# A change to a kernel

A Trainium2 kernel in Tile for eight cores. Each change is traced through the code before it is run; then its result is given, and at the end why.

## The inputs

From the reference program:

~~~python
D_MODEL = 2048
BATCH = 1
SEQ = 256
DEPTH = 1
CHUNK = 64
Q_BLOCK = 128
ATTN_WIDTH = D_MODEL // 2
ATTN_HEAD_DIM = 128
ATTN_HEADS = ATTN_WIDTH // ATTN_HEAD_DIM
CONV_CH = D_MODEL // 4
DW_CONV_LEN = 31
LRU_WIDTH = D_MODEL // 4
LRU_BLOCKS = 4
LRU_BLOCK_DIM = LRU_WIDTH // LRU_BLOCKS
LRU_CONV_LEN = 4
LRU_C = 8.0
MIX_WIDTH = ATTN_WIDTH + CONV_CH + LRU_WIDTH
IN_COLS = 3 * ATTN_WIDTH + 2 * CONV_CH + 2 * LRU_WIDTH
SPLITS = [ATTN_WIDTH, 2 * ATTN_WIDTH, 3 * ATTN_WIDTH,
          3 * ATTN_WIDTH + CONV_CH, 3 * ATTN_WIDTH + 2 * CONV_CH,
          3 * ATTN_WIDTH + 2 * CONV_CH + LRU_WIDTH]
D_FF = -(-8 * D_MODEL // (3 * 256)) * 256
EPS = 1e-6
kernel_name = "hybrid_stickbreak_conformer_rglru_block"
_first_inputs = setup_float32
_narrow_inputs = setup_float32
~~~

The reference program's inputs, by name, type and shape, before any split over the cores:

~~~text
x: bfloat16 [1, 256, 2048]
w_in: bfloat16 [1, 2048, 5120]
w_out: bfloat16 [1, 2048, 2048]
g_pre_mix: bfloat16 [1, 2048]
g_post_mix: bfloat16 [1, 2048]
g_pre_ffn: bfloat16 [1, 2048]
g_post_ffn: bfloat16 [1, 2048]
g_attn_grp: bfloat16 [1, 1024]
g_conv_grp: bfloat16 [1, 512]
g_lru_grp: bfloat16 [1, 512]
dw_conv_w: bfloat16 [1, 31, 512]
dw_conv_b: bfloat16 [1, 512]
conv_ln_g: bfloat16 [1, 512]
conv_ln_b: bfloat16 [1, 512]
lru_conv_w: bfloat16 [1, 4, 512]
lru_conv_b: bfloat16 [1, 512]
lru_w_a: bfloat16 [1, 4, 128, 128]
lru_b_a: bfloat16 [1, 512]
lru_w_i: bfloat16 [1, 4, 128, 128]
lru_b_i: bfloat16 [1, 512]
lru_lambda: bfloat16 [1, 512]
w_gate: bfloat16 [1, 2048, 5632]
w_up: bfloat16 [1, 2048, 5632]
w_down: bfloat16 [1, 5632, 2048]
~~~

## The kernel

This version passes the check below.

~~~python
import contextlib
import numpy as np
import ml_dtypes
import concourse.bass as bass
from concourse import mybir
BF = mybir.dt.bfloat16
F32 = mybir.dt.float32
AF = mybir.ActivationFunctionType
OP = mybir.AluOpType
ET = mybir.EngineType
AX = mybir.AxisListType
CORES = ("core_a", "core_b", "hbm")
ALL = [list(range(8))]
EPS = 1e-6
def input_shard_spec():
    return {
        "w_gate": (None, None, CORES),
        "w_up": (None, None, CORES),
        "w_down": (None, CORES, None),
        "w_out": (None, None, CORES),
    }
def _consts():
    p = np.arange(128)
    negtri = -(p[:, None] >= p[None, :]).astype(np.float32)
    negmask = np.where(p[:, None] >= p[None, :], -1e30, 0.0)
    early = np.concatenate([negtri, negmask, 0 * negmask, negmask], axis=1)
    big = np.zeros((128, 136))
    big[p, (p % 16) * 8 + 7] = 1.0
    esel = np.zeros((128, 128))
    for cb in range(8):
        esel[cb, :] = (p % 8 == cb)
    late = np.concatenate([esel, big], axis=1)
    return early.astype(ml_dtypes.bfloat16), late.astype(ml_dtypes.bfloat16)
def _consts32():
    p = np.arange(128)
    grp = (p[:, None] // 8 == p[None, :] // 8).astype(np.float32)
    selc = np.zeros((16, 256), np.float32)
    selc[0:8:2, 0:128] = 1.0 / 512
    selc[1:8:2, 128:256] = 1.0 / 512
    return grp, selc
def kernel(tc, ins, outs):
    nc = tc.nc
    V, S, G, PE = nc.vector, nc.scalar, nc.gpsimd, nc.tensor
    x = ins["x"]
    out = outs[0]
    iddram = nc.inline_tensor(np.eye(128).astype(ml_dtypes.bfloat16), name="kc_id")
    c_early, c_late = _consts()
    c_grp, c_selc = _consts32()
    edram = nc.inline_tensor(c_early, name="kc_early")
    ldram = nc.inline_tensor(c_late, name="kc_late")
    gdram = nc.inline_tensor(c_grp, name="kc_grp")
    sdram = nc.inline_tensor(c_selc, name="kc_selc")
    rdram = nc.inline_tensor(np.repeat((np.arange(8) >= 4).astype(np.float32)[:, None], 128, 1), name="kc_role")
    def after(d, *earlier):
        for e in earlier:
            tc.add_manual_dep(d.ins, e.ins.name,
                              mybir.DependencyInfo(mybir.DependencyClass.Sync, mybir.DependencyReason.DATA), reason="dma order")
        return d
    with tc.sbuf_pool(name="per", bufs=1) as per, tc.psum_pool(name="misc", bufs=1) as misc, \
            tc.manual_schedule(engines={ET.PE, ET.Activation, ET.DVE, ET.SP}):
        def T(shape, dt, name):
            return per.tile(shape, dt, name=name)
        def MM(shape, dt, name):
            return misc.tile(shape, dt, name=name, tag="mm", bufs=2)
        def small(name, w=1, dt=F32):
            return T([128, w], dt, name)
        early = contextlib.ExitStack()
        e1 = early.enter_context(tc.sbuf_pool(name="e1", bufs=1))
        def E1(shape, dt, name):
            return e1.tile(shape, dt, name=name)
        S.preload_act_table_set("natural_log_exp_and_others")
        zt = T([128, 512], BF, "zt")
        V.memset(zt[:], 0.0)
        ones32_t = T([128, 128], F32, "ones32")
        V.memset(ones32_t[:], 1.0)
        ones32 = ones32_t[:]
        negones32_t = E1([128, 128], F32, "negones32")
        V.memset(negones32_t[:], -1.0)
        ones_t = T([128, 128], BF, "ones")
        V.memset(ones_t[:], 1.0)
        ones = ones_t[:]
        onehot = T([128, 2, 128], BF, "onehot")
        V.memset(onehot[:], 0.0)
        V.memset(onehot[:, 0, 0:1], 1.0)
        V.memset(onehot[:, 1, 1:2], 1.0)
        xa = [(T, E1)[h]([128, 2048], BF, f"xa{h}") for h in range(2)]
        xd = []
        ident_t = T([128, 128], BF, "ident")
        ident = ident_t[:]
        prm = T([16, 128], BF, "prm")
        prt = T([36, 128], BF, "prt")
        prb = T([27, 128], BF, "prb")
        for c in range(2):
            for h in range(2):
                xd.append(nc.sync.dma_start(out=xa[h][:, c * 1024:(c + 1) * 1024], in_=x[0, h * 128:(h + 1) * 128, c * 1024:(c + 1) * 1024]))
        nc.scalar.dma_start(out=ident, in_=iddram[:, :])
        nc.scalar.dma_start(out=prm[:], in_=ins["g_pre_mix"][0].rearrange("(k p) -> k p", p=128))
        pid = nc.partition_id()
        blk = pid & 3
        flag = T([128, 1], F32, "flag")
        nc.scalar.dma_start(out=flag[:], in_=rdram[bass.ds(pid, 1), :].rearrange("a (p b) -> (a p) b", b=1))
        nc.scalar.dma_start(out=prt[0:31, :], in_=ins["dw_conv_w"][0, :, bass.ds(blk * 128, 128)])
        nc.scalar.dma_start(out=prt[31:35, :], in_=ins["lru_conv_w"][0, :, bass.ds(blk * 128, 128)])
        nc.scalar.dma_start(out=prt[35:36, :], in_=ins["lru_lambda"][:, bass.ds(blk * 128, 128)])
        col512 = ["g_conv_grp", "g_lru_grp", "dw_conv_b", "lru_conv_b", "conv_ln_g", "conv_ln_b", "lru_b_a", "lru_b_i"]
        for i, n in ((2, "dw_conv_b"), (3, "lru_conv_b"), (6, "lru_b_a"), (7, "lru_b_i")):
            G.dma_start(out=prb[1 + i:2 + i, :], in_=ins[n][:, bass.ds(blk * 128, 128)])
        G.dma_start(out=prb[11:27, :], in_=ins["g_pre_ffn"][0].rearrange("(k p) -> k p", p=128))
        for i, n in ((4, "conv_ln_g"), (5, "conv_ln_b"), (0, "g_conv_grp"), (1, "g_lru_grp")):
            G.dma_start(out=prb[1 + i:2 + i, :], in_=ins[n][:, bass.ds(blk * 128, 128)])
        G.dma_start(out=prb[0:1, :], in_=ins["g_attn_grp"][:, bass.ds(pid * 128, 128)])
        G.dma_start(out=prb[9:11, :], in_=ins["g_pre_ffn"][0, bass.ds(pid * 256, 256)].rearrange("(k p) -> k p", p=128))
        wai = T([128, 2, 128], BF, "wai")
        cbe = E1([128, 512], BF, "cbe")
        cbl = T([128, 264], BF, "cbl")
        grp_t = T([128, 128], F32, "grp")
        selc = T([128, 256], F32, "selc")
        G.memset(selc[:], 0.0)
        grp = grp_t[:]
        negtri, mask3 = cbe[:, 0:128], cbe[:, 128:512]
        esel, big = cbl[:, 0:128], cbl[:, 128:264]
        win = E1([128, 16, 640], BF, "win")
        wi = ins["w_in"]
        ca = 3072 + (pid & 4) * 256 + blk * 128
        cols = [ca, ca + 512, pid * 128, 1024 + pid * 128, 2048 + pid * 128]
        wind = []
        for n, (i, k0, k1) in enumerate(((0, 0, 8), (1, 0, 8), (0, 8, 16), (1, 8, 16), (2, 0, 8), (2, 8, 16), (3, 0, 16), (4, 0, 16))):
            d = nc.sync.dma_start(out=win[:, k0:k1, i * 128:(i + 1) * 128],
                                  in_=wi[0, k0 * 128:k1 * 128, bass.ds(cols[i], 128)].rearrange("(k p) c -> p k c", p=128))
            if n:
                after(d, xd[2] if n == 1 else xd[3] if n == 2 else wind[n - 3])
            if n == 6:
                nc.sync.dma_start(out=wai[:, 0, :], in_=ins["lru_w_a"][0, bass.ds(blk, 1)].rearrange("n i o -> (n i) o"))
                nc.sync.dma_start(out=wai[:, 1, :], in_=ins["lru_w_i"][0, bass.ds(blk, 1)].rearrange("n i o -> (n i) o"))
                nc.sync.dma_start(out=cbe[:], in_=edram[:, :])
                nc.sync.dma_start(out=selc[0:16, :], in_=sdram[:, :])
            wind.append(d)
        epst = small("epst")
        V.memset(epst[:], EPS)
        def rs(dst, src, n):
            S.activation(dst, src, AF.Ln, scale=1.0 / n, bias=epst[:])
            S.activation(dst, dst, AF.Exp, scale=-0.5)
        lnrow = T([2, 256], F32, "lnrow")
        lnall = T([128, 256], F32, "lnall")
        G.memset(lnall[:], 0.0)
        payf = [T([128, 130], F32, f"pay{h}") for h in range(2)]
        pay = [t[:].bitcast(BF) for t in payf]
        rcvf = [T([128, 8, 130], F32, f"rcv{h}") for h in range(2)]
        rcv = [t[:].bitcast(BF) for t in rcvf]
        pay2f = [T([128, 131], F32, f"pay2{h}") for h in range(2)]
        pay2 = [t[:].bitcast(BF) for t in pay2f]
        rcv2f = [T([128, 8, 131], F32, f"rcv2{h}") for h in range(2)]
        rcv2 = [t[:].bitcast(BF) for t in rcv2f]
        pay3f = [T([128, 129], F32, f"pay3{h}") for h in range(2)]
        pay3 = [t[:].bitcast(BF) for t in pay3f]
        own3f = [T([128, 129], F32, f"own3{h}") for h in range(2)]
        own3 = [t[:].bitcast(BF) for t in own3f]
        PW = ((1024, 1024), (1024, 768, 256))
        srow = [T([1, 128], F32, f"srow{h}") for h in range(2)]
        srall = [T([128, 128], F32, f"srall{h}") for h in range(2)]
        for t in srall:
            G.memset(t[:], 0.0)
        fall = [T([128, 8, 256], BF, f"fall{h}") for h in range(2)]
        def xchg(stream, items):
            with tc.collective(replica_groups=ALL, shared_outs=[o for o, _, _ in items], sems=len(items), stream=stream) as cc:
                todo = []
                for sem, (o, i, kw) in zip(cc.sems, items):
                    inc = cc.remote_dma_broadcast_einops(o, i, remote_sem=sem, **kw)
                    todo.append((sem, inc, o))
                for sem, inc, o in todo:
                    cc.wait_inc(sem, inc, acquire=[o])
        uT = E1([128, 16, 256], BF, "uT")
        xgT = T([128, 16, 256], BF, "xgT")
        ss = small("ss", 2)
        rx = small("rx", 2)
        prmT = T([128, 16], F32, "prmT")
        prtT = T([128, 36], F32, "prtT")
        prbT = T([128, 27], F32, "prbT")
        wo = T([128, 16, 256], BF, "wo")
        xcol = [E1([128, 256], BF, f"xcol{h}") for h in range(2)]
        xown = [T([128, 256], BF, f"xown{h}") for h in range(2)]
        gpm = T([128, 256], BF, "gpm")
        gpf = T([128, 256], BF, "gpf")
        wgu = T([128, 16, 1408], BF, "wgu")
        wd = T([128, 6, 2048], BF, "wd")
        G.memset(wd[64:128, 5, :], 0.0)
        wq = []
        def wload(d, *gate):
            after(d, *([wq[-3]] if len(wq) >= 3 else []), *gate)
            wq.append(d)
        def wgu_piece(i, *gate):
            q, g = divmod(i, 2)
            wload(nc.sync.dma_start(out=wgu[:, 2 * q:2 * q + 2, g * 704:(g + 1) * 704],
                                    in_=ins[("w_gate", "w_up")[g]][0, q * 256:(q + 1) * 256].rearrange("(k p) c -> p k c", p=128)), *gate)
        with early, tc.psum_pool(name="ps1", bufs=1) as ps1:
            flb = ps1.tile([128, 512], F32, name="flb", tag="flb", bufs=1)
            def fill(n):
                for _ in range(n):
                    PE.matmul(flb[:], lhsT=zt[:, 0:128], rhs=zt[:], start=True, stop=True)
            fill(5)
            def ptr_(dst, src, n):
                pp = MM([128, n], BF, "pp")
                PE.transpose(pp[:], src[:], ident[0:n, 0:n])
                V.tensor_copy(dst[:], pp[:])
            def xtr(h, o):
                tp = ps1.tile([128, 8, 128], BF, name="tp", tag="tr", bufs=2)
                for k in range(8):
                    PE.transpose(tp[:, k, :], xa[h][:, (o * 8 + k) * 128:(o * 8 + k + 1) * 128], ident)
                return tp
            def xev(dst, tp, h, o, gT, g0, act):
                if act:
                    for k in range(8):
                        S.activation(dst[:, o * 8 + k, h * 128:(h + 1) * 128], tp[:, k, :], AF.Copy, scale=gT[:, g0 + o * 8 + k:g0 + o * 8 + k + 1])
                else:
                    V.tensor_tensor(dst[:, o * 8:o * 8 + 8, h * 128:(h + 1) * 128], tp[:],
                                    gT[:, g0 + o * 8:g0 + o * 8 + 8].unsqueeze(2).to_broadcast([128, 8, 128]), OP.mult)
            sqj = fall[1][:].rearrange("p a b -> p (a b)")
            ss4 = small("ss4", 4)
            flm, nfl, nfl2 = small("flm"), small("nfl"), small("nfl2")
            for c in range(2):
                for h in range(2):
                    cs = slice(c * 1024, (c + 1) * 1024)
                    S.activation(sqj[:, cs], xa[h][:, cs], AF.Square, accum_out=ss4[:, 2 * c + h:2 * c + h + 1])
            def proj(i, ks=range(16), p=None):
                if p is None:
                    p = ps1.tile([128, 256], F32, name="pj", tag="pj", bufs=2)
                for k in ks:
                    PE.matmul(p[:], lhsT=win[:, k, i * 128:(i + 1) * 128], rhs=uT[:, k, :], start=(k == 0), stop=(k == 15))
                return p
            tps = xtr(0, 0)
            ptr_(prmT, prm, 16)
            xev(uT, tps, 0, 0, prmT, 0, False)
            xev(uT, xtr(1, 0), 1, 0, prmT, 0, False)
            fill(2)
            V.tensor_scalar(flm[:], flag[:], 0.5, 0.5, OP.mult, OP.add)
            V.tensor_scalar(nfl[:], flag[:], -1.0, 1.0, OP.mult, OP.add)
            V.tensor_scalar(nfl2[:], flag[:], -0.5, 0.5, OP.mult, OP.add)
            xev(uT, xtr(0, 1), 0, 1, prmT, 0, False)
            fill(1)
            tps = xtr(1, 1)
            pa = proj(0, range(0, 8))
            pb = proj(1, range(0, 8))
            xev(uT, tps, 1, 1, prmT, 0, False)
            V.tensor_tensor(ss[:], ss4[:, 0:2], ss4[:, 2:4], OP.add)
            rs(rx[:], ss[:], 2048)
            ptr_(prtT, prt, 36)
            la1, la2, cl = small("la1"), small("la2"), small("cl")
            S.activation(la1[:], prtT[:, 35:36], AF.Abs)
            S.activation(la1[:], la1[:], AF.Exp, scale=-1.0)
            S.activation(la1[:], la1[:], AF.Ln, bias=1.0)
            S.preload_act_table_set("exp_and_others")
            pa = proj(0, range(8, 16), pa)
            taps = small("taps", 31)
            dgx = E1([128, 2, 128], F32, "dgx")
            V.tensor_scalar(taps[:], prtT[:, 0:31], nfl[:], None, OP.mult)
            V.scalar_tensor_tensor(taps[:, 27:31], prtT[:, 31:35], flag[:], taps[:, 27:31], OP.mult, OP.add)
            for h in range(2):
                V.tensor_scalar(dgx[:, h, :], ident, rx[:, h:h + 1], None, OP.mult)
            diag = E1([128, 31, 128], BF, "diag")
            def mkdiag(a, b, eng=V):
                for k in range(a, b):
                    eng.tensor_scalar(diag[:, k, :], ident, taps[:, k:k + 1], None, OP.mult)
            ident32 = E1([128, 128], F32, "ident32")
            mkdiag(24, 31, G)
            mkdiag(0, 8)
            prb_ = MM([128, 256], F32, "prb_")
            PE.matmul(prb_[:], lhsT=ones32, rhs=dgx[:].rearrange("p h t -> p (h t)"), start=True, stop=True)
            pb = proj(1, range(8, 16), pb)
            rb = E1([128, 256], F32, "rb")
            V.tensor_copy(rb[:], prb_[:])
            aT = E1([128, 256], F32, "aT")
            V.scalar_tensor_tensor(aT[:], pa[:], flm[:], rb[:], OP.mult, OP.mult)
            mkdiag(8, 10)
            D0 = 20
            def col(i):
                return prbT[:, i:i + 1]
            upad = E1([128, 286], BF, "upad")
            V.memset(upad[:, 0:30], 0.0)
            bT = E1([128, 256], F32, "bT")
            sg = E1([128, 256], F32, "sg")
            b2 = E1([128, 256], F32, "b2")
            V.tensor_tensor(bT[:], pb[:], rb[:], OP.mult)
            S.activation(sg[:], bT[:], AF.Tanh, scale=nfl2[:])
            S.activation(b2[:], bT[:], AF.Square)
            xt00 = xtr(0, 0)
            mkdiag(10, 12)
            V.scalar_tensor_tensor(upad[:, 30:286], sg[:], 1.0, aT[:], OP.add, OP.mult)
            pp = MM([128, 27], BF, "pp")
            PE.transpose(pp[:], prb[:], ident[0:27, 0:27])
            mkdiag(12, 15)
            V.tensor_copy(prbT[:], pp[:])
            mkdiag(15, 17)
            cbt, cbias = small("cbt"), small("cbias")
            V.tensor_scalar(cbt[:], col(3), nfl[:], None, OP.mult)
            mkdiag(17, 19)
            V.scalar_tensor_tensor(cbias[:], col(4), flag[:], cbt[:], OP.mult, OP.add)
            mkdiag(19, D0)
            pc = ps1.tile([128, 256], F32, name="pc", tag="pj", bufs=2)
            pq = proj(2, range(0, 8))
            def conv(a, b):
                for k in range(a, b):
                    PE.matmul(pc[:], lhsT=diag[:, k, :], rhs=upad[:, k:k + 256], start=(k == 0), stop=(k == D0 - 1))
            conv(0, 12)
            conv(24, 31)
            conv(12, D0)
            def pick(a, b, name, w=1):
                t = small(name + "t", w)
                r = small(name, w)
                V.tensor_scalar(t[:], a, nfl[:], None, OP.mult)
                V.scalar_tensor_tensor(r[:], b, flag[:], t[:], OP.mult, OP.add)
                return r
            G.tensor_scalar(b2[:], b2[:], 0.044715, 1.0, OP.mult, OP.add)
            G.tensor_tensor(b2[:], b2[:], bT[:], OP.mult)
            dac = E1([128, 256], F32, "dac")
            V.tensor_scalar(dac[:], upad[:, D0:D0 + 256], taps[:, D0:D0 + 1], cbias[:], OP.mult, OP.add)
            for k in range(D0 + 1, 24):
                V.scalar_tensor_tensor(dac[:], upad[:, k:k + 256], taps[:, k:k + 1], dac[:], OP.mult, OP.add)
            xev(xgT, xt00, 0, 0, prbT, 11, True)
            negtri32 = E1([128, 128], F32, "negtri32")
            G.tensor_copy(negtri32[:], negtri)
            G.tensor_copy(ident32[:], ident)
            pq = proj(2, range(8, 13), pq)
            y12 = E1([128, 2, 256], BF, "y12")
            y1 = E1([128, 256], F32, "y1")
            V.tensor_tensor(y12[:, 0, :], pc[:], dac[:], OP.add)
            S.activation(y12[:, 1, :], y12[:, 0, :], AF.Square)
            V.tensor_tensor(y1[:], pc[:], dac[:], OP.add)
            nba = small("nba", 2)
            V.tensor_scalar(nba[:], prbT[:, 7:9], 0.5, None, OP.mult)
            V.tensor_scalar(la2[:], prtT[:, 35:36], -1.0, 0.0, OP.mult, OP.max)
            V.tensor_tensor(la2[:], la2[:], la1[:], OP.add)
            V.tensor_scalar(cl[:], la2[:], -4.0, None, OP.mult)
            nlb, m80b, tiny = small("nlb"), small("m80b"), small("tiny")
            V.memset(tiny[:], 1e-18)
            V.tensor_scalar(nlb[:], col(6), -1.0, None, OP.mult)
            V.tensor_scalar(m80b[:], col(6), -1.0, -42.0, OP.mult, OP.add)
            fl4 = small("fl4")
            V.tensor_scalar(fl4[:], flag[:], 0.25, None, OP.mult)
            pln = MM([128, 256], F32, "pln")
            PE.matmul(pln[:], lhsT=onehot[:, 0, :], rhs=y12[:, 0, :], start=True, stop=False)
            pg = MM([128, 2, 256], F32, "pg")
            PE.matmul(pg[:, 0, :], lhsT=wai[:, 0, :], rhs=y12[:, 0, :], start=True, stop=True)
            PE.matmul(pln[:], lhsT=onehot[:, 1, :], rhs=y12[:, 1, :], start=False, stop=True)
            PE.matmul(pg[:, 1, :], lhsT=wai[:, 1, :], rhs=y12[:, 0, :], start=True, stop=True)
            def wo_piece(q, *gate):
                wload(nc.sync.dma_start(out=wo[:, 4 * q:4 * q + 4, :], in_=ins["w_out"][0, q * 512:(q + 1) * 512].rearrange("(k p) c -> p k c", p=128)), *gate)
            wo_piece(0, wind[5])
            lnc = V.tensor_copy(lnrow[:], pln[0:2, :])
            xchg("ln", [(lnall[0:16, :], lnrow[:], dict(repeat="R p f -> S (R p) f"))])
            for q in range(1, 4):
                wo_piece(q, lnc)
            nc.sync.dma_start(out=gpm[:], in_=ins["g_post_mix"][:, bass.ds(pid * 256, 256)].to_broadcast([128, 256]))
            for h in range(2):
                nc.sync.dma_start(out=xcol[h][:], in_=x[0, h * 128:(h + 1) * 128, bass.ds(pid * 256, 256)])
            for i in range(6):
                wgu_piece(i)
            pq = proj(2, range(13, 16), pq)
            rr = E1([128, 2, 256], F32, "rr")
            for g in range(2):
                S.activation(rr[:, g, :], pg[:, g, :], AF.Tanh, scale=0.5, bias=nba[:, g:g + 1])
            S.activation(b2[:], b2[:], AF.Tanh, scale=0.7978845608028654)
            G.tensor_scalar(b2[:], b2[:], 1.0, fl4[:], OP.add, OP.mult)
            G.tensor_tensor(b2[:], b2[:], bT[:], OP.mult)
            la = E1([128, 256], F32, "la")
            V.tensor_scalar(la[:], rr[:, 0, :], cl[:], cl[:], OP.mult, OP.add)
            av = E1([128, 256], F32, "av")
            th = E1([128, 256], F32, "th")
            a2 = E1([128, 256], F32, "a2")
            S.activation(th[:], la[:], AF.Tanh)
            S.preload_act_table_set("natural_log_exp_and_others")
            G.tensor_scalar(rr[:, 1, :], rr[:, 1, :], 1.0, None, OP.add)
            G.tensor_tensor(rr[:, 1, :], rr[:, 1, :], y1[:], OP.mult)
            qT = E1([128, 256], BF, "qT")
            V.tensor_tensor(qT[:], pq[:], rb[:], OP.mult)
            gaux = pick(col(1), col(2), "gaux")
            pk = proj(3, range(0, 12))
            pbc = [MM([128, 256], F32, f"pbc{g}") for g in range(2)]
            for g in range(2):
                PE.matmul(pbc[g][:], lhsT=selc[:, g * 128:(g + 1) * 128], rhs=lnall[:], start=True, stop=True)
            pk = proj(3, range(12, 16), pk)
            msq = E1([128, 256], F32, "msq")
            ec = E1([128, 256], F32, "ec")
            var = E1([128, 256], F32, "var")
            yc = E1([128, 256], F32, "yc")
            S.activation(msq[:], pbc[0][:], AF.Square)
            S.activation(a2[:], la[:], AF.Exp, scale=2.0)
            S.activation(av[:], la[:], AF.Exp)
            V.tensor_tensor(var[:], pbc[1][:], msq[:], OP.subtract)
            V.tensor_scalar(var[:], var[:], 0.0, None, OP.max)
            kT = E1([128, 256], BF, "kT")
            V.scalar_tensor_tensor(kT[:], pk[:], 128.0 ** -0.5, rb[:], OP.mult, OP.mult)
            S.activation(var[:], var[:], AF.Ln, bias=epst[:])
            V.scalar_tensor_tensor(a2[:], a2[:], 1.0, th[:], OP.add, OP.mult)
            V.tensor_tensor(yc[:], y1[:], pbc[0][:], OP.subtract)
            S.activation(var[:], var[:], AF.Exp, scale=-0.5)
            S.activation(a2[:], a2[:], AF.Ln, scale=-1.0, bias=tiny[:])
            pv = [ps1.tile([128, 128], F32, name=f"pv{h}", tag="pj", bufs=2) for h in range(2)]
            vv = [E1([128, 128], BF, f"vv{h}") for h in range(2)]
            def vproj(h, ks=range(16)):
                for k in ks:
                    PE.matmul(pv[h][:], lhsT=uT[:, k, h * 128:(h + 1) * 128], rhs=win[:, k, 512:640], start=(k == 0), stop=(k == 15))
            def vevict(h):
                S.activation(vv[h][:], pv[h][:], AF.Copy, scale=rx[:, h:h + 1])
            z0 = ps1.tile([128, 128], F32, name="z0", tag="tr", bufs=2)
            z1 = ps1.tile([128, 256], F32, name="z1", tag="z", bufs=1)
            ab = [E1([128, w], F32, f"ab{w}") for w in (128, 256)]
            sp = [E1([128, w], F32, f"sp{w}") for w in (128, 256)]
            wT = [E1([128, w], BF, f"wT{w}") for w in (128, 256)]
            zr = (z0[:], z1[:])
            def acc(o, lhsT, rhs):
                PE.matmul(o, lhsT=lhsT, rhs=rhs, start=False, stop=True, skip_group_check=True)
            PE.matmul(z0[:], lhsT=ident, rhs=mask3[:, 0:128], start=True, stop=True)
            PE.matmul(z1[:], lhsT=ident, rhs=mask3[:, 128:384], start=True, stop=True)
            vproj(0, range(0, 6))
            acc(z0[:], kT[:, 0:128], qT[:, 0:128])
            acc(z1[:, 0:128], kT[:, 0:128], qT[:, 128:256])
            acc(z1[:, 128:256], kT[:, 128:256], qT[:, 128:256])
            vproj(0, range(6, 16))
            V.tensor_scalar(ab[0][:], zr[0], 40.0, None, OP.min)
            S.activation(ab[0][:], ab[0][:], AF.Exp)
            V.tensor_tensor(yc[:], yc[:], var[:], OP.mult)
            S.activation(a2[:], a2[:], AF.Exp, scale=0.5)
            V.tensor_scalar(ab[1][:], zr[1], 40.0, None, OP.min)
            S.activation(ab[0][:], ab[0][:], AF.Ln, bias=1.0)
            V.tensor_scalar(ec[:], yc[:], col(5), m80b[:], OP.mult, OP.max)
            S.activation(ab[1][:], ab[1][:], AF.Exp)
            S.activation(ec[:], ec[:], AF.Exp, scale=-1.0, bias=nlb[:])
            S.activation(ec[:], ec[:], AF.Ln, bias=1.0)
            vproj(1, range(0, 16))
            V.tensor_tensor(a2[:], a2[:], rr[:, 1, :], OP.mult)
            hs = E1([128, 256], F32, "hs")
            yl = E1([128, 256], F32, "yl")
            HS = (slice(0, 128), slice(128, 256))
            V.tensor_tensor(sp[0][:], zr[0], ab[0][:], OP.max)
            acc(zr[0], negtri32[:], sp[0][:])
            S.activation(wT[0][:], zr[0], AF.Exp)
            S.activation(ab[1][:], ab[1][:], AF.Ln, bias=1.0)
            vevict(0)
            S.activation(ec[:], ec[:], AF.Exp, scale=-1.0)
            vevict(1)
            fill(3)
            V.tensor_tensor_scan(hs[:], av[:], a2[:], 0.0, OP.mult, OP.add)
            G.tensor_tensor(yl[:, HS[1]], hs[:, HS[1]], b2[:, HS[1]], OP.mult)
            V.tensor_scalar(yc[:], yc[:], col(5), col(6), OP.mult, OP.add)
            V.tensor_tensor(sp[1][:], zr[1], ab[1][:], OP.max)
            V.tensor_tensor(yl[:, HS[0]], hs[:, HS[0]], b2[:, HS[0]], OP.mult)
            V.tensor_tensor(yc[:], yc[:], ec[:], OP.mult)
            py = [ps1.tile([128, 128], F32, name=f"py{h}", tag=("pj", "tr")[h], bufs=2) for h in range(2)]
            PE.matmul(py[0][:], lhsT=vv[0][:], rhs=wT[0][:], start=True, stop=True)
            acc(zr[1], negtri32[:], sp[1][:])
            acc(z1[:, 0:128], negones32_t[:], sp[1][:, 128:256])
            sqa = E1([128, 256], BF, "sqa")
            sqx = E1([128, 256], BF, "sqx")
            payd = []
            for h in range(2):
                V.scalar_tensor_tensor(yc[:, HS[h]], yc[:, HS[h]], nfl[:], yl[:, HS[h]], OP.mult, OP.add)
                S.activation(sqa[:, HS[h]], py[h][:], AF.Square)
                S.activation(sqx[:, HS[h]], yc[:, HS[h]], AF.Square)
                V.tensor_scalar(pay[h][:, 128:256], yc[:, HS[h]], gaux[:], None, OP.mult)
                V.tensor_scalar(pay[h][:, 0:128], py[h][:], col(0), None, OP.mult)
                pst = MM([128, 2], F32, "pst")
                for c, sq in enumerate((sqa, sqx)):
                    PE.matmul(pst[:, c:c + 1], lhsT=sq[:, HS[h]], rhs=ones[:, 0:1], start=True, stop=True)
                if h == 0:
                    S.activation(wT[1][:], zr[1], AF.Exp)
                    PE.matmul(py[1][:], lhsT=vv[0][:], rhs=wT[1][:, 0:128], start=True, stop=False)
                    PE.matmul(py[1][:], lhsT=vv[1][:], rhs=wT[1][:, 128:256], start=False, stop=True)
                    fill(2)
                payd.append(V.tensor_copy(pay[h][:, 256:260].bitcast(F32), pst[:]))
                xchg(f"e2{h}", [(rcvf[h][:], payf[h][:], dict(repeat="R p f -> S p R f"))])
            for i in range(6, 8):
                wgu_piece(i, payd[1])
            for d, i_ in ((xown[0][:], x[0, bass.ds(pid * 16, 16), :].rearrange("t (c f) -> (t c) f", f=256)),
                          (xown[1][:], x[0, bass.ds(pid * 16 + 128, 16), :].rearrange("t (c f) -> (t c) f", f=256)),
                          (cbl[:], ldram[:, :]), (grp, gdram[:, :])):
                nc.sync.dma_start(out=d, in_=i_)
            gsrc = ins["g_post_ffn"][0].rearrange("(c f) -> c f", f=256)
            nc.sync.dma_start(out=gpf[:], in_=bass.AP(gsrc.tensor, gsrc.offset, [[0, 16], [256, 8], [1, 256]]))
            xt01 = xtr(0, 1)
            xt10 = xtr(1, 0)
            def xev1(tp, ks, h, o):
                for k in ks:
                    S.activation(xgT[:, 8 * o + k, h * 128:(h + 1) * 128], tp[:, k, :], AF.Copy, scale=col(11 + 8 * o + k))
            xev(xgT, xt01, 0, 1, prbT, 11, False)
            xev1(xt10, range(0, 4), 1, 0)
            fill(3)
            pos, sts_, p2d = [], [], []
            def oproj(h, part=(0, 1, 2)):
                if 0 in part:
                    poa = ps1.tile([128, 256], F32, name="poa", tag="pj", bufs=2)
                    if h == 0:
                        pox = [ps1.tile([128, 256], F32, name=f"pox{g}", tag=("z", "flb")[g], bufs=1)[:] for g in range(2)]
                    else:
                        pt = ps1.tile([128, 2, 256], F32, name="poxb", tag="z", bufs=1)
                        pox = [pt[:, g, :] for g in range(2)]
                    pos.append((poa, pox))
                poa, pox = pos[h]
                for g in part:
                    if g == 0:
                        for r in range(8):
                            PE.matmul(poa[:], lhsT=rcv[h][:, r, 0:128], rhs=wo[:, r, :], start=(r == 0), stop=(r == 7))
                    else:
                        for r in range(4):
                            PE.matmul(pox[g - 1], lhsT=rcv[h][:, 4 * (g - 1) + r, 128:256], rhs=wo[:, 4 + 4 * g + r, :], start=(r == 0), stop=(r == 3))
            def ostat(h):
                st = E1([128, 3], F32, f"st{h}")
                sview = rcv[h][:, :, 256:260].bitcast(F32)
                V.tensor_reduce(st[:, 0:1], sview[:, :, 0], AX.X, OP.add)
                V.tensor_reduce(st[:, 1:3], sview[:, :, 1].rearrange("p (g r) -> p g r", g=2), AX.X, OP.add)
                V.tensor_scalar(st[:, 0:1], st[:, 0:1], 0.5, None, OP.mult)
                sts_.append(st)
            def ostat2(h):
                rs(sts_[h][:], sts_[h][:], 512)
            def omix(h):
                poa, pox = pos[h]
                st = sts_[h]
                y = (aT, bT)[h]
                S.activation(y[:], poa[:], AF.Copy, scale=st[:, 0:1])
                if h == 0:
                    ostat2(1)
                else:
                    xev1(xt10, range(4, 8), 1, 0)
                    xev1(xt11, range(0, 2), 1, 1)
                V.scalar_tensor_tensor(y[:], pox[0], st[:, 1:2], y[:], OP.mult, OP.add)
                V.scalar_tensor_tensor(y[:], pox[1], st[:, 2:3], y[:], OP.mult, OP.add)
                V.tensor_tensor(pay3[h][:, 0:256], y[:], gpm[:], OP.mult)
            def osend(h):
                y = (aT, bT)[h]
                s1 = pay3f[h][:, 128:129]
                jy = E1([128, 256], BF, f"jy{h}")
                jz = E1([128, 256], BF, f"jz{h}")
                yg = pay3[h][:, 0:256]
                S.activation(jy[:], y[:], AF.Square, accum_out=s1)
                S.activation(fall[h][:, 0, :], yg, AF.Square, accum_out=pay2f[h][:, 130:131])
                tp2 = MM([128, 2, 128], BF, "tp2")
                for c in range(2):
                    PE.transpose(tp2[:, c, :], yg[:, c * 128:(c + 1) * 128], ident)
                if h:
                    fill(1)
                prow = MM([1, 128], F32, "prow")
                PE.matmul(prow[:], lhsT=s1, rhs=ident32[:], start=True, stop=True)
                V.scalar_tensor_tensor(jz[:], yg, 2.0, xcol[h][:], OP.mult, OP.mult, accum_out=pay2f[h][:, 129:130])
                if h:
                    vmul(0, 0, 2)
                for c in range(2):
                    if h and c:
                        vadd(0, 0, 2)
                    V.tensor_scalar(pay2[h][:, c * 128:(c + 1) * 128], tp2[:, c, :], col(9 + c), None, OP.mult)
                p2d.append(S.activation(srow[h][:], prow[:], AF.Copy))
                G.tensor_copy(pay2f[h][:, 128:129], s1)
                xchg(f"e3{h}", [(srall[h][0:8, :], srow[h][:], dict(repeat="R p f -> S (R p) f")),
                                (rcv2f[h][:], pay2f[h][:], dict(repeat="R p f -> S p R f")),
                                (own3f[h][:], pay3f[h][:], dict(rearrange="R (S t) f -> S (t R) f"))])
            lnr = [T([128, 128], F32, f"lnr{h}") for h in range(2)]
            r1b = [T([128, 128], BF, f"r1b{h}") for h in range(2)]
            def rowsum(h):
                pr = MM([128, 128], F32, "pr")
                PE.matmul(pr[:], lhsT=ones32, rhs=srall[h][:], start=True, stop=True)
                S.activation(lnr[h][:], pr[:], AF.Ln, scale=1.0 / 2048, bias=epst[:])
                S.activation(r1b[h][:], lnr[h][:], AF.Exp, scale=-0.5)
            v = [xa[0][:].rearrange("p (c t) -> p c t", t=128)]
            r2 = [small(f"r2{h}") for h in range(2)]
            r1 = [small(f"r1{h}") for h in range(2)]
            vst = [small(f"st2{h}", 3) for h in range(2)]
            def vmul(h, a, n):
                src = rcv2[h][:, a // 2:(a + n) // 2, 0:256].rearrange("p r (c t) -> p r c t", c=2)
                V.tensor_tensor(v[h][:, a:a + n, :].rearrange("p (r c) t -> p r c t", c=2), src,
                                r1b[h][:].unsqueeze(1).unsqueeze(1).to_broadcast([128, n // 2, 2, 128]), OP.mult)
            def vadd(h, a, n):
                vs = v[h][:, a:a + n, :]
                V.tensor_tensor(vs, vs, xgT[:, a:a + n, h * 128:(h + 1) * 128], OP.add)
            def vrest(h):
                st = vst[h]
                cks = ((2, 2), (4, 4), (8, 4), (12, 4))
                vmul(h, *cks[0])
                V.tensor_reduce(st[:], rcv2[h][:, :, 256:262].bitcast(F32).rearrange("p r s -> p s r"), AX.X, OP.add)
                rs(r1[h][:], st[:, 0:1], 2048)
                for i in range(4):
                    if i < 3:
                        vmul(h, *cks[i + 1])
                    vadd(h, *cks[i])
                V.tensor_scalar(r2[h][:], st[:, 2:3], r1[h][:], st[:, 1:2], OP.mult, OP.add)
                V.tensor_scalar(r2[h][:], r2[h][:], r1[h][:], ss[:, h:h + 1], OP.mult, OP.add)
                rs(r2[h][:], r2[h][:], 2048)
            ostat(0)
            ostat2(0)
            oproj(0)
            ostat(1)
            omix(0)
            oproj(1, (0,))
            osend(0)
            oproj(1, (1, 2))
            xt11 = xtr(1, 1)
            flb = ps1.tile([128, 512], F32, name="flb2", tag="pj", bufs=2)
            fill(1)
            omix(1)
            rowsum(0)
            fill(2)
            osend(1)
            vrest(0)
            xev1(xt11, range(2, 8), 1, 1)
            for i in range(8, 11):
                wgu_piece(i, p2d[0])
            for i in range(11, 16):
                wgu_piece(i, p2d[1])
            for n in range(4):
                wload(nc.sync.dma_start(out=wd[:, 0:5, n * 512:(n + 1) * 512],
                                        in_=ins["w_down"][0, 0:640, n * 512:(n + 1) * 512].rearrange("(k p) c -> p k c", p=128)))
            wload(nc.sync.dma_start(out=wd[0:64, 5, :], in_=ins["w_down"][0, 640:704, :]))
        with tc.sbuf_pool(name="e2", bufs=1) as e2:
            def E2(shape, dt, name):
                return e2.tile(shape, dt, name=name)
            pd = [[E2([128, w], BF, f"pd{h}{w}{i}") for i, w in enumerate(ws)] for h, ws in enumerate(PW)]
            rd = [[E2([128, w], BF, f"rd{h}{w}{i}") for i, w in enumerate(ws)] for h, ws in enumerate(PW)]
            fin = [E2([128, 256], BF, f"fin{h}") for h in range(2)]
            f = [E2([128, 768], BF, f"f{h}") for h in range(2)]
            v.append(E2([128, 16, 128], BF, "v1")[:])
            hown = [E2([128, 256], F32, f"hown{h}") for h in range(2)]
            with tc.psum_pool(name="ps2", bufs=1, reuse_waits="tile") as ps2:
                for h in range(2):
                    G.memset(f[h][:, 704:768], 0.0)
                def warm():
                    for _ in range(1):
                        PE.matmul(pf[1][2][:], lhsT=zt[:, 0:128], rhs=zt[:], start=True, stop=True)
                def ownres():
                    so = small("so", 2)
                    for h in range(2):
                        V.tensor_copy(so[:, h:h + 1], own3[h][:, 256:258].bitcast(F32))
                    ps_own = MM([128, 2], F32, "ps_own")
                    PE.matmul(ps_own[:], lhsT=grp, rhs=so[:], start=True, stop=True)
                    ro = small("ro", 2)
                    rs(ro[:], ps_own[:], 2048)
                    for h in range(2):
                        V.scalar_tensor_tensor(hown[h][:], own3[h][:, 0:256], ro[:, h:h + 1], xown[h][:], OP.mult, OP.add)
                BW = ((0, 256), (256, 512), (512, 704))
                def bank(i, name):
                    return ps2.tile([128, 512], F32, name=name, tag=f"b{i}", bufs=1)
                BK = ((0, 3, 5), (1, 2, 4))
                bk = [bank(i, f"pf{i}") for i in range(6)]
                pf = [[bk[i] for i in b] for b in BK]
                def up(h, k, js=(0, 1, 2)):
                    wk = wgu[:, k, :].rearrange("p (g c) -> p g c", g=2)
                    for j in js:
                        c0, c1 = BW[j]
                        PE.matmul(pf[h][j][:, 0:2 * (c1 - c0)].rearrange("p (g c) -> p g c", g=2), lhsT=v[h][:, k, :], rhs=wk[:, :, c0:c1], start=(k == 0), stop=(k == 15))
                sl = [E2([128, 704], F32, f"sl{h}") for h in range(2)]
                def act(h, js=(0, 1, 2)):
                    for j in js:
                        c0, c1 = BW[j]
                        w = c1 - c0
                        S.activation(sl[h][:, c0:c1], pf[h][j][:, 0:w], AF.Silu, scale=r2[h][:])
                        V.scalar_tensor_tensor(f[h][:, c0:c1], pf[h][j][:, w:2 * w], r2[h][:], sl[h][:, c0:c1], OP.mult, OP.mult)
                warm()
                for k in range(16):
                    if k == 14:
                        up(1, 0)
                        up(1, 1)
                    up(0, k)
                    if k == 3:
                        rowsum(1)
                        vmul(1, 0, 2)
                        vadd(1, 0, 2)
                        vrest(1)
                    if k == 12:
                        ownres()
                        S.preload_act_table_set("silu_and_others")
                act(0)
                fT = [E2([128, 6, 128], BF, f"fT{h}") for h in range(2)]
                def ftr(h, part):
                    cs = ((0, 1, 2, 3), (4, 5))[part]
                    ptf = MM([128, len(cs), 128], BF, f"ptf{part}")
                    for c in cs:
                        PE.transpose(ptf[:, c - cs[0], :], f[h][:, c * 128:c * 128 + 128], ident)
                    V.tensor_copy(fT[h][:, cs[0]:cs[-1] + 1, :], ptf[:])
                PCS = (((0, 4), (4, 8)), ((0, 4), (4, 7), (7, 8)))
                def down(h, n, between=None):
                    pdn = bank(BK[0][(4 * h + n) % 3], "pdn")
                    for c in range(6):
                        if c == 3 and between:
                            between()
                        PE.matmul(pdn[:], lhsT=fT[h][:, c, :], rhs=wd[:, c, n * 512:(n + 1) * 512], start=(c == 0), stop=(c == 5))
                    return pdn
                def last(h):
                    for i in range(2):
                        pdn = bank(BK[0][(4 * h + 3 + i) % 3], "pdn")
                        c0 = 1536 + 256 * i
                        for c in range(6):
                            PE.matmul(pdn[:, 0:256], lhsT=fT[h][:, c, :], rhs=wd[:, c, c0:c0 + 256], start=(c == 0), stop=(c == 5))
                        if i == 0:
                            V.tensor_copy(pd[h][1][:, 512:768], pdn[:, 0:256])
                        else:
                            done = S.activation(pd[h][2][:], pdn[:, 0:256], AF.Copy)
                        psend(h, 1 + i)
                    return done
                def psend(h, i):
                    xchg(f"d{h}{i}", [(rd[h][i][:], pd[h][i][:], dict(rearrange="R (S t) f -> S (R t) f"))])
                def dsend(h, n, pdn):
                    for i, (b0, b1) in enumerate(PCS[h]):
                        if b0 <= 2 * n < b1:
                            o = pd[h][i][:, (2 * n - b0) * 256:(2 * n - b0 + 2) * 256]
                            if n % 2:
                                S.activation(o, pdn[:], AF.Copy)
                            else:
                                V.tensor_copy(o, pdn[:])
                            if 2 * n + 2 == b1:
                                psend(h, i)
                pz = [bank(BK[1][1 + h], f"pz{h}") for h in range(2)]
                def gsum(h, i):
                    b0, b1 = PCS[h][i]
                    for c in range(b0, b1):
                        PE.matmul(pz[h][:, 0:256], lhsT=big[:, 7 - c:135 - c], rhs=rd[h][i][:, (c - b0) * 256:(c - b0 + 1) * 256], start=(c == 0), stop=(c == 7))
                osum = {}
                FQ = (((0, 128),), ((0, 32), (32, 64), (64, 96), (96, 128)))
                def fin_a(h):
                    jo = E2([128, 256], BF, f"jo{h}")
                    so = small(f"sz{h}")
                    S.activation(jo[:], pz[h][:, 0:256], AF.Square, accum_out=so[:])
                    o1 = E2([128, 256], F32, f"o1{h}")
                    V.tensor_tensor(o1[:], pz[h][:, 0:256], gpf[:], OP.mult)
                    osum[h] = so, o1
                def fin_b(h):
                    so, o1 = osum[h]
                    pso = MM([128, 1], F32, "pso")
                    PE.matmul(pso[:], lhsT=grp, rhs=so[:], start=True, stop=True)
                    ro = small(f"rz{h}")
                    rs(ro[:], pso[:], 2048)
                    V.scalar_tensor_tensor(fin[h][:], o1[:], ro[:], hown[h][:], OP.mult, OP.add)
                    for q0, q1 in FQ[h]:
                        xchg(f"f{h}{q0}", [(fall[h][q0:q1], fin[h][q0:q1], dict(repeat="R p f -> S p R f"))])
                def store(h, *gate):
                    ov = out[0, h * 128:(h + 1) * 128, :].rearrange("(r t) (c f) -> (t c) r f", r=8, c=8)
                    for q0, q1 in FQ[h]:
                        after(nc.sync.dma_start(out=ov[q0:q1], in_=fall[h][q0:q1]), *gate)
                for k in range(2, 6):
                    up(1, k)
                for i in range(2):
                    ftr(0, i)
                for n, k in ((0, 6), (1, 8), (2, 10)):
                    up(1, k)
                    up(1, k + 1)
                    dsend(0, n, down(0, n))
                for j in range(3):
                    for k in range(12, 16):
                        up(1, k, (j,))
                    act(1, (j,))
                S.preload_act_table_set("natural_log_exp_and_others")
                dsend(0, 3, down(0, 3, lambda: ftr(1, 0)))
                ftr(1, 1)
                dsend(1, 0, down(1, 0))
                gsum(0, 0)
                gsum(0, 1)
                fin_a(0)
                dsend(1, 1, down(1, 1, lambda: fin_b(0)))
                dsend(1, 2, down(1, 2))
                done = last(1)
                store(0, done)
                for i in range(3):
                    gsum(1, i)
                fin_a(1)
                fin_b(1)
                store(1)
~~~

## The check

Each version is built for the chip and then run in the instruction-level simulator with its race detector on. The run must end, and the outputs must be finite and agree with the reference within bounds. A version can fail by a data race, a semaphore race, a deadlock, NaN or inf, wrong values, a read of memory that it has not written, or a refusal by the build. The simulator fills memory that was never written with NaN and refuses most reads of bytes that still belong to an earlier tile. Tile gives a tile its slot at its first write; tiles of one tag take their slots in the order in which the code first writes them, while other ready work may be reordered; a deadlock over slots is found when the kernel is built.

## Change 1, to the kernel above

~~~diff
--- before.py
+++ after.py
@@ -24,16 +24,12 @@
     negtri = -(p[:, None] >= p[None, :]).astype(np.float32)
     negmask = np.where(p[:, None] >= p[None, :], -1e30, 0.0)
     early = np.concatenate([negtri, negmask, 0 * negmask, negmask], axis=1)
-    big = np.zeros((128, 136))
-    big[p, (p % 16) * 8 + 7] = 1.0
-    esel = np.zeros((128, 128))
-    for cb in range(8):
-        esel[cb, :] = (p % 8 == cb)
-    late = np.concatenate([esel, big], axis=1)
+    late = np.zeros((128, 48))
+    late[p, 16 + p % 16] = 1.0
     return early.astype(ml_dtypes.bfloat16), late.astype(ml_dtypes.bfloat16)
 def _consts32():
     p = np.arange(128)
-    grp = (p[:, None] // 8 == p[None, :] // 8).astype(np.float32)
+    grp = (p[:, None] % 16 == p[None, :] % 16).astype(np.float32)
     selc = np.zeros((16, 256), np.float32)
     selc[0:8:2, 0:128] = 1.0 / 512
     selc[1:8:2, 128:256] = 1.0 / 512
@@ -112,13 +108,13 @@
         G.dma_start(out=prb[9:11, :], in_=ins["g_pre_ffn"][0, bass.ds(pid * 256, 256)].rearrange("(k p) -> k p", p=128))
         wai = T([128, 2, 128], BF, "wai")
         cbe = E1([128, 512], BF, "cbe")
-        cbl = T([128, 264], BF, "cbl")
+        cbl = T([128, 48], BF, "cbl")
         grp_t = T([128, 128], F32, "grp")
         selc = T([128, 256], F32, "selc")
         G.memset(selc[:], 0.0)
         grp = grp_t[:]
         negtri, mask3 = cbe[:, 0:128], cbe[:, 128:512]
-        esel, big = cbl[:, 0:128], cbl[:, 128:264]
+        big = cbl[:]
         win = E1([128, 16, 640], BF, "win")
         wi = ins["w_in"]
         ca = 3072 + (pid & 4) * 256 + blk * 128
@@ -470,12 +466,12 @@
                 xchg(f"e2{h}", [(rcvf[h][:], payf[h][:], dict(repeat="R p f -> S p R f"))])
             for i in range(6, 8):
                 wgu_piece(i, payd[1])
-            for d, i_ in ((xown[0][:], x[0, bass.ds(pid * 16, 16), :].rearrange("t (c f) -> (t c) f", f=256)),
-                          (xown[1][:], x[0, bass.ds(pid * 16 + 128, 16), :].rearrange("t (c f) -> (t c) f", f=256)),
+            for d, i_ in ((xown[0][:], x[0, bass.ds(pid * 16, 16), :].rearrange("t (c f) -> c t f", f=256)),
+                          (xown[1][:], x[0, bass.ds(pid * 16 + 128, 16), :].rearrange("t (c f) -> c t f", f=256)),
                           (cbl[:], ldram[:, :]), (grp, gdram[:, :])):
                 nc.sync.dma_start(out=d, in_=i_)
             gsrc = ins["g_post_ffn"][0].rearrange("(c f) -> c f", f=256)
-            nc.sync.dma_start(out=gpf[:], in_=bass.AP(gsrc.tensor, gsrc.offset, [[0, 16], [256, 8], [1, 256]]))
+            nc.sync.dma_start(out=gpf[:], in_=bass.AP(gsrc.tensor, gsrc.offset, [[256, 8], [0, 16], [1, 256]]))
             xt01 = xtr(0, 1)
             xt10 = xtr(1, 0)
             def xev1(tp, ks, h, o):
@@ -550,7 +546,7 @@
                 G.tensor_copy(pay2f[h][:, 128:129], s1)
                 xchg(f"e3{h}", [(srall[h][0:8, :], srow[h][:], dict(repeat="R p f -> S (R p) f")),
                                 (rcv2f[h][:], pay2f[h][:], dict(repeat="R p f -> S p R f")),
-                                (own3f[h][:], pay3f[h][:], dict(rearrange="R (S t) f -> S (t R) f"))])
+                                (own3f[h][:], pay3f[h][:], dict(rearrange="R (S t) f -> S (R t) f"))])
             lnr = [T([128, 128], F32, f"lnr{h}") for h in range(2)]
             r1b = [T([128, 128], BF, f"r1b{h}") for h in range(2)]
             def rowsum(h):
@@ -707,8 +703,9 @@
                 pz = [bank(BK[1][1 + h], f"pz{h}") for h in range(2)]
                 def gsum(h, i):
                     b0, b1 = PCS[h][i]
-                    for c in range(b0, b1):
-                        PE.matmul(pz[h][:, 0:256], lhsT=big[:, 7 - c:135 - c], rhs=rd[h][i][:, (c - b0) * 256:(c - b0 + 1) * 256], start=(c == 0), stop=(c == 7))
+                    for c in sorted(range(b0, b1), key=lambda c: c % 2):
+                        j, e = divmod(c, 2)
+                        PE.matmul(pz[h][32 * j:32 * j + 32, 0:256], lhsT=big[:, 16 - 16 * e:48 - 16 * e], rhs=rd[h][i][:, (c - b0) * 256:(c - b0 + 1) * 256], start=(e == 0), stop=(e == 1), tile_position=(0, 32 * j))
                 osum = {}
                 FQ = (((0, 128),), ((0, 32), (32, 64), (64, 96), (96, 128)))
                 def fin_a(h):
@@ -728,9 +725,9 @@
                     for q0, q1 in FQ[h]:
                         xchg(f"f{h}{q0}", [(fall[h][q0:q1], fin[h][q0:q1], dict(repeat="R p f -> S p R f"))])
                 def store(h, *gate):
-                    ov = out[0, h * 128:(h + 1) * 128, :].rearrange("(r t) (c f) -> (t c) r f", r=8, c=8)
-                    for q0, q1 in FQ[h]:
-                        after(nc.sync.dma_start(out=ov[q0:q1], in_=fall[h][q0:q1]), *gate)
+                    ov = out[0, h * 128:(h + 1) * 128, :].rearrange("(r t) (c f) -> c t r f", r=8, c=8)
+                    for c in range(8):
+                        after(nc.sync.dma_start(out=ov[c], in_=fall[h][16 * c:16 * c + 16]), *gate)
                 for k in range(2, 6):
                     up(1, k)
                 for i in range(2):
@@ -756,6 +753,7 @@
                 store(0, done)
                 for i in range(3):
                     gsum(1, i)
+                PE.matmul(bank(BK[0][0], "dm")[:, 0:1], lhsT=zt[:, 0:128], rhs=zt[:, 0:1], start=True, stop=True)
                 fin_a(1)
                 fin_b(1)
                 store(1)
~~~

### Trace

1. The diff, hunk by hunk.
 - `_consts`: `late` shrinks from 264 to 48 columns; `esel` goes, and the selector has ones at `late[p, 16 + p % 16]`.
 - `_consts32`: `grp` groups by `% 16` instead of `// 8`.
 - `cbl` becomes `[128, 48]`, `big = cbl[:]`.
 - `xown[h]` loads use a three-dimensional source `c t f`; `gpf` uses `[[256, 8], [0, 16], [1, 256]]`.
 - `own3f` exchange: `S (t R) f` becomes `S (R t) f`.
 - `gsum`: M=32 matmuls into four partition quadrants of `pz[h]` (tags b2, b4), with `tile_position`.
 - `store`: eight DMAs per half, 16 partitions each.
 - One added matmul into a new tile `dm`, tag b0.

2. Names. `esel` is assigned in the old text and read nowhere else printed. `big` is read only in `gsum`. `cbl` and `ldram` are both 48 wide, so `(cbl[:], ldram[:, :])` matches. `late[p, 16 + p % 16]` touches columns 16 to 31, inside 48. Columns 0–15 and 32–47 stay zero and are loaded by the DMA too, so no selector read is of unwritten bytes.

3. Selector arithmetic. For e=0 the slice is `big[:, 16:48]`: column m is one where m = p % 16, so output rows 0–15 take the sum and rows 16–31 take zero. For e=1 it is `big[:, 0:32]`: one at m = 16 + p % 16, so rows 16–31 take the sum. The `rd` layout comes from `"R (S t) f -> S (R t) f"`, so partition p = 16R + t and p % 16 = t. Chunk c = 2j+e therefore lands at partition 32j + 16e + t = 16c + t. First trip c=0: rows 0–15. Middle c=5: j=2, e=1, rows 80–95. Last c=7: rows 112–127. The eight chunks fill all 128 rows.

4. Do the start flags erase sums? Order in `gsum(0, 0)`: c = 0, 2, 1, 3; in `gsum(0, 1)`: 4, 6, 5, 7. For h=1 the pieces (0,4), (4,7), (7,8) give 0,2,1,3, then 4,6,5, then 7. In every quadrant the e=0 matmul precedes the e=1 matmul. Four groups are open in one bank, two at a time. The Trainium skill, on PSUM, says `first_mm` clears the bits of the bank only over the 32-partition quadrants written, and that groups in different quadrants of one bank are independent. The start for c=2 touches quadrant 1 alone and leaves quadrant 0's bits set. Within a quadrant, e=0 writes all 32 rows, zeros included, so e=1 adds onto defined data. No erased sum and no unwritten row.

5. Is the operand legal? K=128 from partition 0, M=32, output at partitions 32j, `tile_position=(0, 32j)`. The skill on TensorE requires the column position to match the output start partition, at 0, 32, 64 or 96; it does. Both operands are bf16, the output is fp32, and N=256 fits one bank. Could two column tiles collide in one bank? All use the full row range, so they differ only in column tile. The PSUM page allows different column tiles in one bank at once; the ban concerns row tiles, and there are none here.

6. Is `fin_a` able to read early? It reads `pz[h][:, 0:256]`, all quadrants. The last writer on PE is c=7. Matmuls complete in program order by the TensorE page, so a wait on that last writer covers the other seven. The first `gsum` matmul carries the reuse wait for b2 (`pf[1][1]`) or b4 (`pf[1][2]`), whose readers are in `act(1, (j,))`, earlier in program order. A partial-quadrant first write still takes the whole slot, and the following PE writes queue behind it.

7. The new `dm` tile. Tag b0, bufs=1. Users of b0: `pf0`; `pdn` for (h=0,n=0), index 0; (0,3), index 3%3=0; (1,2), index 6%3=0. `last(1)` uses index 7%3=1 (b3) and 8%3=2 (b5). So `dm` waits only for `down(1, 2)` to be evacuated by `dsend`, a Vector copy since n=2 is even. That copy comes before `last(1)` and depends on nothing PE does after `dm`. No cycle. The operands are `zt`, memset at the start; the output is one fp32 column. Nothing reads the tile, as `flb` is likewise only written. It shares no bank with `pz[1]` in b4, so it cannot race `fin_a(1)`.

8. The token layout downstream. `own3` at receiver S now has partition 16R + t from sender R, whose 256 columns are column block R: partition 16c + t. Its form equals the already used `d` exchange, and the shape `[128, 129]` divides into 8 by 16. In `ownres`, `grp` sums over partitions of equal t, that is over the eight column blocks of one token, which is the row statistic over 2048. In `fin_b` the same `grp` sums `so` from `pz` in 16c + t order. The only printed uses of `grp` are these two, and both move to the new order together.

9. `xown[h]`: source `x[0, pid*16 (+128) .. +16, :]` as `c t f`, 8 by 16 by 256 = 32768 elements, in order c, t, f; destination `[128, 256]`, same count, row 16c + t. Does the shape difference break the load? The `gpf` line already pairs a three-dimensional source with a `[128, 256]` destination, though with a static offset, while `win` shows a permuted view with a register offset. The combination is new, but each part has a printed instance. The destination keeps partition in dim 0, so no later dim steps partitions. The last dim is contiguous. `gpf[16c + t, f] = g[256c + f]`, with step 0 over t on the source, where a repeat is allowed. `hown` = own3 × ro + xown then agrees row by row.

10. `store`. `ov` is c, t, r, f; `ov[c]` is `[16, 8, 256]` and `fall[h][16c:16c+16]` is `[16, 8, 256]`. `fall[p, R, f]` comes from core R's `fin` at p = 16c + t, meaning token 16R + t and column 256c + f. The output row (r t) = 16r + t, column (c f) = 256c + f. Matches for c=0, 3, 7.
   Does a DMA straddle two arrivals for h=1? The pieces are 0–32, 32–64, 64–96 and 96–128; c=0,1 fall in the first, c=6,7 in the last. Each store reads one piece, and the exchange lists exactly that slice in `acquire=[o]`. For h=0 all eight depend on the single exchange and on `done`. The destinations are disjoint in DRAM. DMA start partitions of 16c need no quadrant alignment: an element-aligned address suffices.

11. PE neighbours: `gsum(1, 2)` is followed by `dm`, then the fp32 `grp` matmul of `fin_b(1)`, which waits for `so[:]` from ScalarE. The program order of the collectives is unchanged, and none was added or dropped, so the cores still issue the same exchanges in the same order.

12. Weighing. The permutation is carried through every consumer: `rd`, `pz`, `gpf`, `own3`, `xown`, `grp`, `fin`, `fall` and `out`. The riskiest new access is the quadrant-wise accumulation in `pz`, closed by `start=(e == 0)` under an even-first sort with quadrant-local clearing. The remaining risk is acceptance of the `xown` source shape or of the column tile by the builder. The forecast is a pass.

Verdict before the run: it passes the check (chance of passing: 84 in 100).

### Result

The version passed the check.

## Why change 1 passed

A near version deadlocked:

~~~text
concourse.bass_interp.DeadlockException: Deadlock detected!
Tile pdn_1041 (needed by I-1042, InstMatmult from kernel.py::677) is waiting for a slot of tag 'b0' of pool 'ps2' (bufs=1); all of that tag's slots are held by pf0_908.
If the tiles on a line above must be live at the same time, raise bufs= for their tag or give some of them another tag.
Core 0, ins I-1043, InstMatmult from kernel.py::677 deadlocked waiting for instruction I-1042, InstMatmult from kernel.py::677 to start in instruction I-1043
Core 0, ins I-1044, InstMatmult from kernel.py::677 deadlocked waiting for instruction I-1043, InstMatmult from kernel.py::677 to start in instruction I-1044
[cut]
~~~

From that version to this one:

~~~diff
--- before.py
+++ after.py
@@ -727,6 +727,6 @@
                 def store(h, *gate):
                     ov = out[0, h * 128:(h + 1) * 128, :].rearrange("(r t) (c f) -> c t r f", r=8, c=8)
-                    for q0, q1 in FQ[h]:
-                        after(nc.sync.dma_start(out=ov[q0 // 16:q1 // 16], in_=fall[h][q0:q1]), *gate)
+                    for c in range(8):
+                        after(nc.sync.dma_start(out=ov[c], in_=fall[h][16 * c:16 * c + 16]), *gate)
                 for k in range(2, 6):
                     up(1, k)
@@ -754,5 +754,5 @@
                 for i in range(3):
                     gsum(1, i)
-                PE.matmul(bk[0][:, 0:1], lhsT=zt[:, 0:128], rhs=zt[:, 0:1], start=True, stop=True)
+                PE.matmul(bank(BK[0][0], "dm")[:, 0:1], lhsT=zt[:, 0:128], rhs=zt[:, 0:1], start=True, stop=True)
                 fin_a(1)
                 fin_b(1)
~~~

The easiest place to break was the added matmul after `gsum(1, i)`. In the near version it wrote `bk[0][:, 0:1]`, the tile `pf0`. Tag `b0` has `bufs=1`, and three later `pdn` tiles use it: `BK[0][(4 * h + n) % 3]` is bank 0 for (0,0), (0,3) and (1,2). A write to `pf0` after them means `pf0` cannot be released before that write, while PE must pass `down(0, 0)` first, whose `pdn` needs the slot. The message says this: `pdn_1041` waits for tag `b0`, held by `pf0_908`, and later matmuls queue behind. The build finds the cycle, so there is no program.

Here `bank(BK[0][0], "dm")` is a new tile of that tag. `pf0` then ends at `act(0)`, and `dm` follows the (1,2) `pdn`, whose only reader is the `V.tensor_copy` of `dsend`; nothing in that chain waits for `dm`.

The layout change holds because `start=(e == 0)` comes before e=1 in each 32-partition quadrant, and the PSUM page limits clearing to written quadrants. `pz`, `gpf`, `xown`, `own3` and `ov` all use row 16c + t, and `grp` sums the rows of equal t; `rd` keeps row 16R + t for sender R, as before the change. The store lines also differ between the versions; the message does not concern them.

The trace in hindsight. The forecast was right, and step 7 decided it: it counted the `b0` users and closed on the copy in `dsend`. Recounted: 0, 3 and 6 mod 3 give bank 0; 7 and 8 give b3 and b5. Step 7 did not ask what writing the old `pf0` tile would do, which is the fault of the near version.

Steps 3, 4 and 10 recount correctly: rows 16c + t, even chunks first, 16-partition stores inside 32-partition pieces. No step's conclusion is false, but step 12 lists `rd` among the permuted tiles, and the diff leaves the layout of `rd` as it was.

Step 9 left the `xown` source shape to printed analogues, and step 12 left builder acceptance of it and of `tile_position` open; the passing run settles both for the checker. Behaviour on a chip is not run.

To carry over. When a matmul is added late in a kernel whose PSUM tags have one slot and whose `manual_schedule` lists PE, check whether it writes a tile whose tag later tiles have since taken; a write to the old tile keeps its slot and, with PE held to the written order, blocks them.
